# A change to a kernel

A Trainium2 kernel in raw Bass. Each change is traced through the code before it is run; then its result is given, and at the end why.

## The inputs

From the reference program:

~~~python
D_MODEL = 1024
BATCH = 1
SEQ = 1024
DEPTH = 1
CHUNK = 64
N_META = 16
N_SB_HEADS = 8
SB_HEAD_DIM = 64
SB_WIDTH = N_SB_HEADS * SB_HEAD_DIM
CONV_CHANNELS = 512
CONV_KERNEL = 31
MIX_WIDTH = SB_WIDTH + CONV_CHANNELS
IN_COLS = 3 * SB_WIDTH + 2 * CONV_CHANNELS
D_FF = ((8 * D_MODEL // 3 + 255) // 256) * 256
QUERY_BLOCK = 128
EPS = 1e-6
kernel_name = "hybrid_stickbreak_conformer_conv_block"
_drawn_inputs = setup_inputs
def setup_inputs(seed: int = 0) -> dict:
    key = jax.random.key(seed)
    ks = jax.random.split(key, 16)
    f32 = jnp.float32
    nrm = lambda k, shape, s: jax.random.normal(k, shape, f32) * s
    return {
        "x": jax.random.normal(ks[0], (BATCH, SEQ, D_MODEL), f32),
        "meta_tokens": nrm(ks[1], (N_META, D_MODEL), 1.0),
        "mix_norm_g": 1.0 + nrm(ks[2], (DEPTH, D_MODEL), 0.02),
        "w_in": nrm(ks[3], (DEPTH, D_MODEL, IN_COLS), D_MODEL ** -0.5),
        "conv_dw_w": nrm(ks[4], (DEPTH, CONV_KERNEL, CONV_CHANNELS), CONV_KERNEL ** -0.5),
        "conv_dw_b": nrm(ks[5], (DEPTH, CONV_CHANNELS), 0.02),
        "conv_ln_g": 1.0 + nrm(ks[6], (DEPTH, CONV_CHANNELS), 0.02),
        "conv_ln_b": nrm(ks[7], (DEPTH, CONV_CHANNELS), 0.02),
        "w_out": nrm(ks[8], (DEPTH, MIX_WIDTH, D_MODEL), MIX_WIDTH ** -0.5),
        "ffn_norm_g": 1.0 + nrm(ks[9], (DEPTH, D_MODEL), 0.02),
        "w_gate": nrm(ks[10], (DEPTH, D_MODEL, D_FF), D_MODEL ** -0.5),
        "w_up": nrm(ks[11], (DEPTH, D_MODEL, D_FF), D_MODEL ** -0.5),
        "w_down": nrm(ks[12], (DEPTH, D_FF, D_MODEL), D_FF ** -0.5),
        "final_norm_g": 1.0 + nrm(ks[13], (D_MODEL,), 0.02),
    }
def setup_inputs(seed=0):
    import zlib
    import numpy as np
    out = dict(_drawn_inputs(seed))
    spreads = {}
    factors = {'mix_norm_g': 4.137,
     'conv_dw_b': 3.813,
     'conv_ln_g': 15.863,
     'conv_ln_b': 36.056,
     'ffn_norm_g': 4.37,
     'final_norm_g': 20.543}
    for name, (base, spread) in spreads.items():
        noise = np.random.default_rng([zlib.crc32(name.encode()), seed]).standard_normal(out[name].shape)
        drawn = base * np.exp(spread * noise) if base else spread * noise
        out[name] = __import__('jax').numpy.asarray(drawn.astype(out[name].dtype))
    for name, factor in factors.items():
        out[name] = (out[name] * factor).astype(out[name].dtype)
    return out
~~~

## The kernel

This version passes the check below. Parts that the changes do not touch are left out, as marked.

~~~python
import math
from contextlib import ExitStack
import concourse.bass as bass
from concourse import mybir
F32 = mybir.dt.float32
F32R = mybir.dt.float32r
BF16 = mybir.dt.bfloat16
ALU = mybir.AluOpType
ACT = mybir.ActivationFunctionType
P = 128
BANK = 512
PASSES = ((0, 0), (0, 1), (1, 0))
def hybrid_block(nc, x, meta_tokens, mix_norm_g, w_in, conv_dw_w, conv_dw_b, conv_ln_g, conv_ln_b,
                 w_out, ffn_norm_g, w_gate, w_up, w_down, final_norm_g, out, v_dram):
    D = x.shape[2]
    L = x.shape[1]
    META = meta_tokens.shape[0]
    T = META + L
    KD = D // P
    TILES = L // P
    CONV_K, CH = conv_dw_w.shape[1], conv_dw_w.shape[2]
    FF = w_gate.shape[2]
    CHUNKS = FF // P // 2
    SB = w_out.shape[1] - CH
    DH = 64
    PAIRS = SB // (2 * DH)
    KB = T // P + 1
    PAD = CONV_K - 1 - META
# ... lines 29 to 40 left out
    UNITS = [(h, i) for h in range(2) for i in range(TILES)]
# ... lines 42 to 53 left out
        for _, i in UNITS:
            c.append(c[-1] + len(f(i)))
        return c
    CZ, CT = counted(z_chunks), counted(t_banks)
    NZ, NT, NU, NG = CZ[-1], CT[-1], len(UNITS), len(UNITS) // 4
    assert NZ % 2 == 0 and NT % 4 == 0
    GROUPS = ([("k", g) for g in range(3)] + [("q", g) for g in range(2)]
              + [("cg", g) for g in range(3)] + [("ca", g) for g in range(3)])
    FIRST = 5
    DVE_G = {("k", g): g for g in range(3)} | {("q", g): 3 + g for g in range(2)} | {("ca", g): 5 + g for g in range(3)}
    NP = CONV_K + 3
    ctx = ExitStack()
    with ctx:
        def sem(name):
            return ctx.enter_context(nc.semaphore(name))
        def region(name, size, *stages):
            found = []
            for tensors in stages:
                with ExitStack() as stack:
                    for n, shape, dt in tensors:
                        found.append(stack.enter_context(nc.sbuf_tensor(n, shape, dt)))
            ctx.enter_context(nc.sbuf_tensor(name, [P, size], F32))
            return found
        (hn_hi, hn_lo, wo_hi, wo_lo, gu1_hi, gu1_lo, wd_hi, wd_lo, wd_raw, act_hi, act_lo, sil, prod) = region(
            "region1", 2 * KD * T,
            [("hn_hi", [P, KD, T], F32R), ("hn_lo", [P, KD, T], F32R)],
            [("wo_hi", [P, KD, D], F32R), ("wo_lo", [P, KD, D], F32R)],
            [("gu1_hi", [P, 2, KD, P], F32R), ("gu1_lo", [P, 2, KD, P], F32R),
             ("wd_hi", [P, 2, D], F32R), ("wd_lo", [P, 2, D], F32R), ("wd_raw", [P, 2, D], F32),
# ... lines 83 to 91 left out
        (wv_hi, wv_lo, mix) = region(
            "region3", KD * L,
            [("wv_hi", [P, KD, SB], F32R), ("wv_lo", [P, KD, SB], F32R)],
            [("mix", [P, TILES, KD, P], F32)])
        (wp_hi, wp_lo, ms_hi, ms_lo, xn2, g2b, ost, gfb) = region(
            "region4", 4 * KD * P,
            [("wp_hi", [P, 2, KD, P], F32R), ("wp_lo", [P, 2, KD, P], F32R)],
            [("ms_hi", [P, 2, 4, P], F32R), ("ms_lo", [P, 2, 4, P], F32R), ("xn2", [P, D], F32),
             ("g2b", [P, D], F32)],
            [("ost", [P, 2, D], F32), ("gfb", [P, D], F32)])
        (par_nat, u_pad, u_next, acc, gu0_hi, gu0_lo) = region(
            "region5", PAD + 2 * T + 2 * L,
            [("par_nat", [NP, CH], F32)],
            [("u_pad", [P, PAD + T], F32), ("u_next", [P, T], F32), ("acc", [P, 2, L], F32)],
            [("gu0_hi", [P, 2, KD, P], F32R), ("gu0_lo", [P, 2, KD, P], F32R)])
        def keep(name, shape, dt):
            return ctx.enter_context(nc.sbuf_tensor(name, shape, dt))
# ... lines 109 to 114 left out
        par = keep("par", [P, 4, NP], F32)
        parp = keep("parp", [P, NP], F32)
        half = keep("half", [P, 1], F32)
        sumsq = keep("sumsq", [P, 3 * (TILES + 1)], F32)
        var = keep("var", [P, 3 * (TILES + 1)], F32)
        rstd = keep("rstd", [P, 3 * (TILES + 1)], F32)
# ... lines 121 to 131 left out
        xt_ready, xhi_ready, xlo_ready = sem("xt_ready"), sem("xhi_ready"), sem("xlo_ready")
# ... lines 133 to 136 left out
        pj_ready, pj_free_dve, pj_free_act = sem("pj_ready"), sem("pj_free_dve"), sem("pj_free_act")
        pj_hi = sem("pj_hi")
        k_dup, v_loaded, v_zeroed = sem("k_dup"), sem("v_loaded"), sem("v_zeroed")
        u_zeroed, u_ready, conv_step = sem("u_zeroed"), sem("u_ready"), sem("conv_step")
        z_ready, z_free, scanned, w_ready = sem("z_ready"), sem("z_free"), sem("scanned"), sem("w_ready")
        tail_zeroed, t_ready, t_copied, pv_used, pv_evac = sem("tail_zeroed"), sem("t_ready"), sem("t_copied"), sem("pv_used"), sem("pv_evac")
        ln_t, ln_stat, ln_agg, ln_var_s, ln_rstd_s, ln_norm = sem("ln_t"), sem("ln_stat"), sem("ln_agg"), sem("ln_var_s"), sem("ln_rstd_s"), sem("ln_norm")
        ln_back, ln_silu, ms_hi_s, ms_lo_s, ms_used = sem("ln_back"), sem("ln_silu"), sem("ms_hi_s"), sem("ms_lo_s"), sem("ms_used")
        wo_ready, h_ready = sem("wo_ready"), sem("h_ready")
        xres_loaded = [sem("xres_loaded0"), sem("xres_loaded1")]
        h_sumsq, h_var, h_rstd, hn_ready = sem("h_sumsq"), sem("h_var"), sem("h_rstd"), sem("hn_ready")
        ht_ready, hhi_ready, hlo_ready = sem("ht_ready"), sem("hhi_ready"), sem("hlo_ready")
        wd_loaded, dhi_done, dlo_done = sem("wd_loaded"), sem("dhi_done"), sem("dlo_done")
        g_ready, u_ready2, silu_done, prod_done = sem("g_ready"), sem("u_ready2"), sem("silu_done"), sem("prod_done")
# ... lines 151 to 156 stand in the diff
        CH_WO = CH_LOOP + 4 * (PAIRS - 1)
        CH_GU = CH_WO + KD
        def pj_bank(kind, g):
            return PJ + GROUPS.index((kind, g)) % 2
        def pj_count(kind, g, p):
            return 6 + 11 * p + GROUPS.index((kind, g)) + 1
        def used_up(kind, p):
            return pj_ready, pj_count(kind, 1 if kind == "q" else 2, p)
# ... lines 165 to 173 left out
        def _(sp):
# ... lines 175 to 208 left out
            sp.wait_ge(v_stored[0], 16 * 5)
            sp.wait_ge(v_stored[1], 16 * 4)
            sp.wait_ge(v_zeroed, 1)
            def pair_loads(p, more):
                if more:
                    load_tile(CH_LOOP + 4 * p, 0, w_in_t, CG0 + P * (p + 1))
                    load_tile(CH_LOOP + 4 * p + 1, 1, w_in_t, CA0 + P * (p + 1))
# ... lines 216 to 222 stand in the diff
                sp.dma_start(vs[0:T - FB * P, FB, :], v_dram[FB * P:T, bass.ds(P * p, P)]).then_inc(v_loaded, 16)
                sp.wait_ge(pj_free_dve, 3 + 8 * p + 3)
                sp.dma_start(kd[DH:2 * DH, :, :, :].bitcast(F32), kd[0:DH, :, :, :].bitcast(F32)).then_inc(k_dup, 16)
                if more:
# ... lines 227 to 237 left out
            for i in range(TILES):
                sp.wait_ge(ms_lo_s, 2 * i + 2)
                sp.dma_start(mix[:, i, :, :].rearrange("p k t -> p (k t)"),
                             x[0, i * P:(i + 1) * P, :]).then_inc(xres_loaded[i % 2], 16)
            sp.wait_ge(wo_ready, 2 * TILES)
            sp.wait_ge(ht_ready, TILES)
            sp.dma_start(gfb[:, :], final_norm_g.partition_broadcast(P)).then_inc(gf_loaded, 16)
            def ffn_loads(c, more):
# ... lines 246 to 252 stand in the diff
                    load_tile(CH_GU + 2 * f + 5, 1, w_up_t, P * (f + 2))
            with sp.Fori(0, CHUNKS - 1) as c:
                ffn_loads(c, True)
            ffn_loads(CHUNKS - 1, False)
            for i in range(TILES):
                sp.wait_ge(o_ready, i + 1)
                sp.dma_start(out[0, i * P:(i + 1) * P, :], ost[:, i % 2, :]).then_inc(o_stored[i % 2], 16)
            for s in o_stored:
# ... lines 261 to 266 stand in the diff
            pool.memset(half[:, :], -0.5).then_inc(consts, 1)
            pool.memset(ones[:, :], 1.0).then_inc(consts, 1)
            pool.memset(zeros[:, :], 0.0).then_inc(consts, 1)
            pool.wait_ge(consts, 6)
            pool.affine_select(out=ident[:, :], in_=ident[:, :], compare_op=ALU.not_equal, fill=1.0,
                               base=0, pattern=[[-1, P]], channel_multiplier=1).then_inc(consts, 1)
            pool.affine_select(out=ident_bf[:, :], in_=ident_bf[:, :], compare_op=ALU.not_equal, fill=1.0,
                               base=0, pattern=[[-1, P]], channel_multiplier=1).then_inc(consts, 1)
            pool.affine_select(out=mask_bf[:, :], in_=mask_bf[:, :], compare_op=ALU.is_ge, fill=0.0,
                               base=0, pattern=[[1, P]], channel_multiplier=-1).then_inc(consts, 1)
            def root(src, v, dst, scale, ready, n, v_sem, r_sem):
                pool.wait_ge(ready, n)
                pool.tensor_scalar(v, src, scale, EPS, ALU.mult, ALU.add).then_inc(v_sem, 1)
                pool.wait_ge(v_sem, n)
                rows = src.shape[0]
                pool.tensor_tensor(dst, v, half[0:rows, :], ALU.pow).then_inc(r_sem, 1)
# ... lines 283 to 285 left out
            def lo(j, slot, dst, hi):
                pool.wait_ge(whi_done, j + 1)
                pool.tensor_tensor(dst, raw[:, slot, :], hi.bitcast(F32), ALU.subtract).then_inc(wlo_done, 1)
            def wp(t, slot):
                return t[:, slot, :, :].rearrange("p k c -> p (k c)")
# ... lines 291 to 293 left out
            x_root(1)
            for t in range(2, TILES + 1):
# ... lines 296 to 305 stand in the diff
            pool.memset(vs[:, KB - 1, :], 0.0).then_inc(v_zeroed, 1)
            def pair(p, more):
                if more:
# ... lines 309 to 316 stand in the diff
                        for m in (2, 3):
                            lo(CH_LOOP + 4 * p + m, m % 2, wp(wp_lo, m % 2), wp(wp_hi, m % 2))
# ... lines 319 to 326 stand in the diff
                pool.wait_ge(ln_agg, i + 1)
# ... lines 328 to 339 stand in the diff
                    lo(CH_GU + 2 * f + 2 + n, n, wp(gu1_lo, n), wp(gu1_hi, n))
                if more:
                    for n in range(2):
                        lo(CH_GU + 2 * f + 4 + n, n, wp(gu0_lo, n), wp(gu0_hi, n))
                pool.wait_ge(dhi_done, c + 1)
                pool.tensor_tensor(wd_lo[:, :, :], wd_raw[:, :, :], wd_hi[:, :, :].bitcast(F32), ALU.subtract).then_inc(dlo_done, 1)
# ... lines 346 to 352 left out
        def _(act):
            def hi(j, slot, dst, wait=None):
                if wait:
                    act.wait_ge(*wait)
                act.wait_ge(raw_loaded[slot], 8 * (j - slot) + 16)
                act.activation(dst, raw[:, slot, :], ACT.Copy).then_inc(whi_done, 1)
            def wp(slot):
                return wp_hi[:, slot, :, :].rearrange("p k c -> p (k c)")
# ... lines 361 to 374 left out
            def copy_v(b):
                act.wait_ge(v_ready, b + 1)
                if b >= 2:
                    act.wait_ge(v_stored[b % 2], 16 * (b // 2))
                act.activation(v_stage[:, b % 2, :], ps[:, PV + b % 2, :], ACT.Copy).then_inc(v_copied, 1)
                act.wait_ge(v_copied, b + 1)
                if b < T // P:
                    act.dma_start(v_dram[b * P:(b + 1) * P, :], v_stage[:, b % 2, :]).then_inc(v_stored[b % 2], 16)
# ... lines 383 to 388 stand in the diff
                if t < 4:
                    j = t
                    hi(j, j % 2, wv_hi[:, 2 * j:2 * j + 2, :].rearrange("p k c -> p (k c)"))
# ... lines 392 to 394 left out
                if t == 7:
                    hi(CH_CG0, 0, wp(0))
                if t == 8:
# ... lines 398 to 411 stand in the diff
            act.wait_ge(v_stored[1], 16 * 4)
            act.wait_ge(xlo_ready, TILES + 1)
            def split_hi(kind, g, p):
# ... lines 415 to 483 stand in the diff
                act.wait_ge(ln_back, i + 1)
                for c in range(4):
                    act.activation(mix[:, i, 4 + c, :], ps[:, Z + 1, c * P:(c + 1) * P], ACT.Silu,
                                   bias=par[:, c, CONV_K + 2:CONV_K + 3],
                                   scale=par[:, c, CONV_K + 1:CONV_K + 2]).then_inc(ln_silu, 1)
            def mix_hi(i, part):
                if i and part == 0:
                    act.wait_ge(ms_used, i)
                if i and part == 1:
                    act.wait_ge(wo_ready, 2 * i)
                if part:
                    act.wait_ge(ln_silu, 4 * (i + 1))
                act.activation(ms_hi[:, part, :, :], mix[:, i, 4 * part:4 * part + 4, :], ACT.Copy).then_inc(ms_hi_s, 1)
            def square_h(i):
                act.wait_ge(h_ready, 2 * (i + 1))
                if i:
                    act.wait_ge(ht_ready, i)
                act.activation(xn2[:, :], mix[:, i, :, :].rearrange("p k t -> p (k t)"), ACT.Square,
                               accum_out=sumsq[:, TILES + 1 + i:TILES + 2 + i]).then_inc(h_sumsq, 1)
            def evac_h(i):
# ... lines 504 to 522 stand in the diff
                hi(j, n, dst[:, n, :, :].rearrange("p k c -> p (k c)"), wait)
            def silu(f):
                for tg in range(2):
                    act.wait_ge(g_ready, 2 * f + tg + 1)
                    act.wait_ge(prod_done, 2 * f)
                    act.activation(sil[:, tg * BANK:(tg + 1) * BANK], ps[:, PJ + tg, :], ACT.Silu).then_inc(silu_done, 1)
# ... lines 529 to 549 left out
            for i in range(TILES):
                act.wait_ge(d_added, 16 * (CHUNKS - 1) + 2 * (i + 1))
                if i == 0:
                    act.wait_ge(hlo_ready, TILES)
                if i >= 2:
                    act.wait_ge(o_stored[i % 2], 16 * (i // 2))
                act.activation(ost[:, i % 2, :], mix[:, i, :, :].rearrange("p k t -> p (k t)"), ACT.Square,
# ... lines 557 to 562 stand in the diff
            def norm_x(t):
                r = META if t == 0 else P
# ... lines 565 to 567 left out
                dve.scalar_tensor_tensor(out=xnorm[0:r, t % 2, :], in0=xin[0:r, t % 2, :], scalar=rstd[0:r, t:t + 1],
                                         in1=g1b[0:r, :], op0=ALU.mult, op1=ALU.mult).then_inc(xn_ready, 1)
# ... lines 570 to 586 left out
                dve.tensor_tensor(u_next[:, c0:c0 + n], ps[:, pj_bank("ca", g), 0:n], u_next[:, c0:c0 + n],
                                  ALU.mult).then_inc(pj_free_dve, 1)
            def split_lo(kind, g, p):
                c0, n = tok(kind, g)
                order = DVE_G[kind, g]
                for h in range(2):
                    dve.wait_ge(pj_hi, 10 * p + 2 * order + h + 1)
                    src = ps[DH * h:DH * h + DH, pj_bank(kind, g), 0:n]
                    if kind == "k":
                        dst, high = kd[0:DH, h, 1, c0:c0 + n], kd[0:DH, h, 0, c0:c0 + n]
                    else:
# ... lines 598 to 647 stand in the diff
                pair(p, True)
            pair(PAIRS - 1, False)
# ... lines 650 to 659 left out
            def mix_lo(i, part):
                dve.wait_ge(ms_hi_s, 2 * i + part + 1)
                dve.tensor_tensor(ms_lo[:, part, :, :], mix[:, i, 4 * part:4 * part + 4, :],
                                  ms_hi[:, part, :, :].bitcast(F32), ALU.subtract).then_inc(ms_lo_s, 1)
            def residual(i):
                dve.wait_ge(xres_loaded[i % 2], 16 * (i // 2 + 1))
                hrow = mix[:, i, :, :].rearrange("p k t -> p (k t)")
                for dh in range(2):
                    dve.wait_ge(wo_ready, 2 * i + dh + 1)
                    c = slice(dh * BANK, (dh + 1) * BANK)
                    dve.tensor_tensor(hrow[:, c], ps[:, (PJ, PV)[i % 2] + dh, :], hrow[:, c], ALU.add).then_inc(h_ready, 1)
            def norm_h(i):
# ... lines 672 to 675 left out
                dve.scalar_tensor_tensor(out=xn2[:, :], in0=mix[:, i, :, :].rearrange("p k t -> p (k t)"),
                                         scalar=rstd[:, n:n + 1], in1=g2b[:, :], op0=ALU.mult, op1=ALU.mult).then_inc(hn_ready, 1)
            def lo_h(i):
                dve.wait_ge(hhi_ready, i + 1)
                dve.tensor_tensor(hn2_lo[:, :, i * P:(i + 1) * P],
                                  ps[:, TB:TB + 2, :].rearrange("p b (k t) -> p (b k) t", k=4),
                                  hn2_hi[:, :, i * P:(i + 1) * P].bitcast(F32), ALU.subtract).then_inc(hlo_ready, 1)
# ... lines 683 to 701 stand in the diff
                for tg in range(2):
                    c = slice(tg * BANK, (tg + 1) * BANK)
                    dve.wait_ge(silu_done, 2 * f + tg + 1)
                    dve.wait_ge(u_ready2, 2 * f + tg + 1)
                    dve.wait_ge(act_lo_s, f)
                    dve.tensor_tensor(prod[:, c], sil[:, c], ps[:, Z + tg, :], ALU.mult).then_inc(prod_done, 1)
# ... lines 708 to 739 left out
            for i in range(TILES):
                for dh in range(2):
# ... lines 742 to 746 left out
                    dve.tensor_tensor(hrow, ps[:, TB + n % 4, :], hrow, ALU.add).then_inc(d_added, 1)
                if i:
                    norm_out(i - 1)
# ... lines 750 to 755 stand in the diff
                last = pe.transpose(ps[:, PJ, c * NP:(c + 1) * NP], par_nat[:, c * P:(c + 1) * P], ident[0:NP, 0:NP])
# ... lines 757 to 767 left out
            def project_v(b):
                c0 = min(b * P, T - P)
                if b == 0:
                    pe.wait_ge(wlo_done, 4)
                pe.wait_ge(xlo_ready, min(b + 2, TILES + 1))
                if b >= 2:
                    pe.wait_ge(v_copied, b - 1)
                hn, wv = (hn_hi, hn_lo), (wv_hi, wv_lo)
                for k in range(KD):
                    for s, m in PASSES:
                        last = pe.matmul(ps[:, PV + b % 2, :], hn[s][:, k, c0:c0 + P], wv[m][:, k, :],
                                         start=(k == 0 and s == m == 0), stop=(k == KD - 1 and s == 1))
# ... lines 780 to 789 stand in the diff
                    waits = []
                    if g == 0:
# ... lines 792 to 795 left out
                        waits.append((wlo_done, n + 1))
                    if idx >= 2:
                        before = GROUPS[idx - 2]
                        if loop or idx - 2 >= FIRST:
                            waits.append(freed(*before, p))
                    else:
# ... lines 802 to 807 stand in the diff
                        pe.wait_ge(*w)
                    w_, hn = (wp_hi, wp_lo), (hn_hi, hn_lo)
                    for k in range(KD):
                        for s, m in PASSES:
                            last = pe.matmul(ps[:, pj_bank(kind, g), 0:n], w_[s][:, slot, k, :], hn[m][:, k, c0:c0 + n],
# ... lines 813 to 829 stand in the diff
                                             stop=(part == 1 and c0 + used <= d0))
                        lo, hi = max(d0, c0), c0 + used
                        if hi > lo:
                            last = pe.matmul(ps[:, Z + m % 2, lo - c0:hi - c0], ident_bf[:, :],
                                             mask_bf[:, lo - d0:hi - d0], start=False, stop=True)
                        last.then_inc(z_ready, 1)
                def transpose_w(n, banks):
                    h, i = UNITS[n]
                    for b in banks:
                        m = CT[n] + b
                        if b == 0:
# ... lines 841 to 847 stand in the diff
                        last.then_inc(t_ready, 1)
                def attend(n):
# ... lines 850 to 868 stand in the diff
                    if n < NU:
# ... lines 870 to 875 left out
            with pe.Fori(0, PAIRS - 1) as p:
                pair(p, True)
# ... lines 878 to 884 stand in the diff
                    last = pe.transpose(ps[:, Z, c * P:(c + 1) * P], mix[:, i, 4 + c, :], ident[:, :])
# ... lines 886 to 892 left out
            def w_out_part(i, part):
                if i == 0 and part == 0:
                    pe.wait_ge(wlo_done, CH_WO + KD)
                if i >= 2 and part == 0:
                    pe.wait_ge(h_ready, 2 * (i - 1))
                pe.wait_ge(ms_lo_s, 2 * i + part + 1)
                ms, wo = (ms_hi, ms_lo), (wo_hi, wo_lo)
                for dh in range(2):
                    for k in range(4):
                        for s, m in PASSES:
                            last = pe.matmul(ps[:, (PJ, PV)[i % 2] + dh, :], ms[s][:, part, k, :],
                                             wo[m][:, 4 * part + k, dh * BANK:(dh + 1) * BANK],
                                             start=(part == 0 and k == 0 and s == m == 0),
                                             stop=(part == 1 and k == 3 and s == 1))
                    if part:
                        last.then_inc(wo_ready, 1)
                if not part:
                    last.then_inc(ms_used, 1)
            def transpose_h(i):
                pe.wait_ge(hn_ready, i + 1)
                pe.wait_ge(hlo_ready, i)
                for k in range(KD):
                    last = pe.transpose(ps[:, TB + k // 4, (k % 4) * P:(k % 4 + 1) * P],
# ... lines 916 to 936 stand in the diff
                        for k in range(KD):
                            for s, m in PASSES:
                                last = pe.matmul(ps[:, bank, :], w_[s][:, n, k, :],
                                                 hn2[m][:, k, tg * BANK:(tg + 1) * BANK],
                                                 start=(k == 0 and s == m == 0), stop=(k == KD - 1 and s == 1))
# ... lines 942 to 948 stand in the diff
                        n = 2 * i + dh
                        if not (first and n < 4):
                            pe.wait_ge(d_added, 16 * c + n - 3)
                        for t in range(2):
                            for s, m in PASSES:
                                last = pe.matmul(ps[:, TB + n % 4, :], a[s][:, t, i * P:(i + 1) * P],
# ... lines 955 to 963 stand in the diff
            gate_up(3, 1)
            with pe.Fori(2, CHUNKS) as c:
                gate_up(2 * c, 0)
# ... lines 967 to 971 left out
def kernel(**inputs):
# ... lines 973 to 977 left out
    for name in _INS:
        a = np.ascontiguousarray(inputs[name])
        arrays[f"in_{name}"] = a
        args.append(nc.dram_tensor(f"in_{name}", a.shape, mybir.dt.from_np(a.dtype), kind="ExternalInput").ap())
# ... lines 982 to 989 left out
~~~

## The check

Each version is built for the chip and then run in the instruction-level simulator with its race detector on. The run must end, and the outputs must be finite and agree with the reference within bounds. A version can fail by a data race, a semaphore race, a deadlock, NaN or inf, wrong values, a read of memory that it has not written, or a refusal by the build. The simulator fills memory that was never written with NaN and refuses most reads of bytes that still belong to an earlier tile. The race detector takes semaphore waits and drains, with what follows from them, as order. Queue order serves between TensorE's matmuls and transposes, except in the row-tile case below; on another engine it does not order a compute instruction's write after an earlier compute instruction's read, whatever the distance. It also counts as data races, when nothing orders them, two engines on one PSUM bank and 32-partition quadrant, reads included; two matmuls from different row tiles of one tiling mode into one bank and quadrant; and two Pool instructions in which different Q7 cores both read or both write the same 16 partitions, the cores being counted from each operand's start partition. A wait on an engine's compute instruction covers its earlier compute instructions. Most reads of SBUF or PSUM bytes last written under another tensor's name are refused, padding included.

## Change 1, to the kernel above

~~~diff
--- before.py
+++ after.py
@@ -151,6 +151,10 @@
         act_hi_s, act_lo_s, d_ready, d_added = sem("act_hi_s"), sem("act_lo_s"), sem("d_ready"), sem("d_added")
         o_sumsq, o_var, o_rstd, o_ready = sem("o_sumsq"), sem("o_var"), sem("o_rstd"), sem("o_ready")
         o_stored = [sem("o_stored0"), sem("o_stored1")]
+        def past(n):
+            return n + 1
+        HELD_BACK = 2
+        EARLY = 15
         block = ctx.enter_context(nc.Block())
         CH_V, CH_CG0, CH_CA0, CH_K0, CH_Q0 = 0, 4, 5, 6, 7
         CH_LOOP = 8
@@ -216,7 +220,7 @@
                 else:
                     for k in range(2):
                         load_chunk(CH_WO + k, raw[:, k, :], w_out_t[:, k, :], k)
-                sp.wait_ge(pv_used, NT * p)
+                sp.wait_ge(pv_used, past(NT * p))
                 FB = T // P
                 sp.dma_start(vs[:, 0:FB, :], v_dram[0:FB * P, bass.ds(P * p, P)].rearrange(
                     "(b p) c -> p b c", p=P)).then_inc(v_loaded, 16)
@@ -246,7 +250,7 @@
                 f = 2 * c
                 load_tile(CH_GU + 2 * f + 2, 0, w_gate_t, P * (f + 1))
                 load_tile(CH_GU + 2 * f + 3, 1, w_up_t, P * (f + 1))
-                sp.wait_ge(dlo_done, c)
+                sp.wait_ge(dlo_done, past(c))
                 sp.dma_start(wd_raw[:, :, :], w_down_t[:, bass.ds(f, 2), :]).then_inc(wd_loaded, 16)
                 if more:
                     load_tile(CH_GU + 2 * f + 4, 0, w_gate_t, P * (f + 2))
@@ -261,6 +265,7 @@
                 sp.wait_ge(s, 16 * TILES // 2)
         @block.gpsimd
         def _(pool):
+            pool.sem_inc(dlo_done, 1)
             pool.memset(ident[:, :], 0.0).then_inc(consts, 1)
             pool.memset(ident_bf[:, :], 0.0).then_inc(consts, 1)
             pool.memset(mask_bf[:, :], -1e30).then_inc(consts, 1)
@@ -296,10 +301,12 @@
                 if t < 6:
                     lo(t - 2, t % 2, wv(wv_lo, t - 2), wv(wv_hi, t - 2))
                 x_root(t)
-            for j in (CH_CG0, CH_CA0, CH_K0, CH_Q0):
+            for j in (CH_CG0, CH_CA0):
                 lo(j, j % 2, wp(wp_lo, j % 2), wp(wp_hi, j % 2))
             pool.wait_ge(par_ready, 1)
             pool.memset(u_pad[:, 0:PAD], 0.0).then_inc(u_zeroed, 1)
+            for j in (CH_K0, CH_Q0):
+                lo(j, j % 2, wp(wp_lo, j % 2), wp(wp_hi, j % 2))
             pool.wait_ge(xlo_ready, TILES + 1)
             pool.wait_ge(v_stored[0], 16 * 5)
             pool.wait_ge(v_stored[1], 16 * 4)
@@ -309,8 +316,11 @@
                     for n in range(2):
                         lo(CH_LOOP + 4 * p + n, n, wp(wp_lo, n), wp(wp_hi, n))
                 for n, (h, i) in enumerate(UNITS):
+                    if not more and n in (3, 11):
+                        for k in range(0, 6) if n == 3 else range(6, KD):
+                            lo(CH_WO + k, k % 2, wo_lo[:, k, :], wo_hi[:, k, :])
                     if i < 3:
-                        pool.wait_ge(t_ready, NT * p + (CT[n - 2] if n >= 3 else 0))
+                        pool.wait_ge(t_ready, past(NT * p + (CT[n - 2] if n >= 3 else 0)))
                         zero = zeros[:, :].broadcast_to([P, KB * P - width(i)])
                         pool.tensor_tensor(wbeta[:, n % 3, width(i):KB * P], zero, zero, ALU.mult).then_inc(tail_zeroed, 1)
                     if i == 2 and h == 0 and more:
@@ -319,8 +329,6 @@
             with pool.Fori(0, PAIRS - 1) as p:
                 pair(p, True)
             pair(PAIRS - 1, False)
-            for k in range(KD):
-                lo(CH_WO + k, k % 2, wo_lo[:, k, :], wo_hi[:, k, :])
             for n in range(2):
                 lo(CH_GU + n, n, wp(gu0_lo, n), wp(gu0_hi, n))
             for i in range(TILES):
@@ -328,12 +336,13 @@
                 pool.tensor_scalar(ln_var[:, i:i + 1], bn2[:, 2 * i + 1:2 * i + 2], 1.0, EPS, ALU.mult, ALU.add).then_inc(ln_var_s, 1)
                 pool.wait_ge(ln_var_s, i + 1)
                 pool.tensor_tensor(ln_rstd[:, i:i + 1], ln_var[:, i:i + 1], half[:, :], ALU.pow).then_inc(ln_rstd_s, 1)
-                if i >= 1:
-                    h_root = TILES + i
+                if i >= 2:
+                    h_root = TILES + i - 1
                     root(sumsq[:, h_root:h_root + 1], var[:, h_root:h_root + 1], rstd[:, h_root:h_root + 1],
-                         1.0 / D, h_sumsq, i, h_var, h_rstd)
-            n = 2 * TILES
-            root(sumsq[:, n:n + 1], var[:, n:n + 1], rstd[:, n:n + 1], 1.0 / D, h_sumsq, TILES, h_var, h_rstd)
+                         1.0 / D, h_sumsq, i - 1, h_var, h_rstd)
+            for i in range(TILES - 1, TILES + 1):
+                n = TILES + i
+                root(sumsq[:, n:n + 1], var[:, n:n + 1], rstd[:, n:n + 1], 1.0 / D, h_sumsq, i, h_var, h_rstd)
             def ffn(c, more):
                 f = 2 * c
                 for n in range(2):
@@ -383,6 +392,8 @@
                 else:
                     n = T - b * P
                     act.dma_start(v_dram[b * P:T, :], v_stage[P - n:P, b % 2, :]).then_inc(v_stored[b % 2], 16)
+            for s in (z_free, t_copied, pv_evac):
+                act.sem_inc(s, 1)
             square_x(0)
             square_x(1)
             for t in range(TILES + 1):
@@ -398,14 +409,21 @@
                     hi(CH_CA0, 1, wp(1))
                 if t >= 3:
                     copy_v(t - 3)
-            for b in range(TILES - 2, TILES + 1):
-                copy_v(b)
             def sigmoid_gate(p):
                 for g, (c0, n) in enumerate(ALL_TOKENS):
                     act.wait_ge(pj_ready, pj_count("cg", g, p))
                     act.activation(u_next[:, c0:c0 + n], ps[:, pj_bank("cg", g), 0:n], ACT.Sigmoid).then_inc(pj_free_act, 1)
+            def conv_input(p):
+                act.wait_ge(conv_step, past((CONV_K + 1) * p))
+                act.wait_ge(pj_free_dve, 3 + 8 * p)
+                act.activation(parp[:, :], par[:, bass.ds(p, 1), :].rearrange("p a c -> p (a c)"), ACT.Copy).then_inc(u_ready, 1)
+                act.activation(u_pad[:, PAD:PAD + T], u_next[:, :], ACT.Copy).then_inc(u_ready, 1)
             act.wait_ge(par_ready, 1)
             sigmoid_gate(-1)
+            act.wait_ge(u_zeroed, 1)
+            conv_input(0)
+            for b in range(TILES - 2, TILES + 1):
+                copy_v(b)
             hi(CH_K0, 0, wp(0), used_up("cg", -1))
             hi(CH_Q0, 1, wp(1), used_up("ca", -1))
             act.wait_ge(v_stored[0], 16 * 5)
@@ -415,69 +433,66 @@
                 c0, n = tok(kind, g)
                 act.wait_ge(pj_ready, pj_count(kind, g, p))
                 if g == 0:
-                    act.wait_ge(z_ready, NZ * p)
+                    act.wait_ge(z_ready, past(NZ * p))
                 for h in range(2):
                     dst = kd[0:DH, h, 0, c0:c0 + n] if kind == "k" else qst[0:DH, h, g * BANK:(g + 1) * BANK]
                     act.activation(dst, ps[DH * h:DH * h + DH, pj_bank(kind, g), 0:n], ACT.Copy).then_inc(pj_hi, 1)
             def pair(p, more):
-                act.wait_ge(conv_step, (CONV_K + 1) * p)
-                act.wait_ge(pj_free_dve, 3 + 8 * p)
-                act.wait_ge(u_zeroed, 1)
-                act.activation(parp[:, :], par[:, bass.ds(p, 1), :].rearrange("p a c -> p (a c)"), ACT.Copy).then_inc(u_ready, 1)
-                act.activation(u_pad[:, PAD:PAD + T], u_next[:, :], ACT.Copy).then_inc(u_ready, 1)
                 for g in range(3):
                     split_hi("k", g, p)
                 if more:
                     hi(CH_LOOP + 4 * p, 0, wp(0), used_up("k", p))
-                for g in range(2):
-                    split_hi("q", g, p)
+                split_hi("q", 0, p)
                 if more:
+                    split_hi("q", 1, p)
                     hi(CH_LOOP + 4 * p + 1, 1, wp(1), used_up("q", p))
                     act.wait_ge(u_ready, 2 * p + 2)
                     sigmoid_gate(p)
                     hi(CH_LOOP + 4 * p + 2, 0, wp(0), used_up("cg", p))
                 def sigmoids(n):
                     h, i = UNITS[n]
-                    act.wait_ge(t_ready, NT * p + (CT[n - 2] if n >= 3 else 0))
+                    act.wait_ge(t_ready, past(NT * p + (CT[n - 2] if n >= 3 else 0)))
                     chunks = z_chunks(i)
                     for c, (c0, _, used) in enumerate(chunks):
                         m = CZ[n] + c
-                        act.wait_ge(z_ready, NZ * p + m + 1)
+                        act.wait_ge(z_ready, past(NZ * p + m + 1))
                         zp = ps[:, Z + m % 2, 0:used]
                         act.activation(gq[:, n % 3, c0:c0 + used], zp, ACT.Sigmoid, scale=-SCALE)
                         act.activation(wbeta[:, n % 3, c0:c0 + used], zp, ACT.Sigmoid, scale=SCALE).then_inc(z_free, 1)
                 def copy_t(n):
                     for b, blocks in enumerate(t_banks(UNITS[n][1])):
                         m = CT[n] + b
-                        act.wait_ge(t_ready, NT * p + m + 1)
-                        act.wait_ge(pv_used, NT * p + max(m - 3, 0))
+                        act.wait_ge(t_ready, past(NT * p + m + 1))
+                        act.wait_ge(pv_used, past(NT * p + max(m - 3, 0)))
                         c = len(blocks) * P
                         act.activation(w_t[:, m % 4, 0:len(blocks), :].rearrange("p b t -> p (b t)"),
                                        ps[:, TB + m % 2, 0:c], ACT.Copy).then_inc(t_copied, 1)
                 def evac_attention(g):
                     h = g // 2
-                    act.wait_ge(pv_used, NT * p + CT[4 * g + 4])
+                    act.wait_ge(pv_used, past(NT * p + CT[4 * g + 4]))
                     act.activation(mix[DH * h:DH * h + DH, 4 * (g % 2):4 * (g % 2) + 4, bass.ds(p, 1), :].rearrange("p i a t -> p i (a t)"),
                                    ps[DH * h:DH * h + DH, PV + g % 2, :].rearrange("p (i t) -> p i t", i=4),
                                    ACT.Copy).then_inc(pv_evac, 1)
                 sigmoids(0)
                 sigmoids(1)
-                if more:
-                    hi(CH_LOOP + 4 * p + 3, 1, wp(1), used_up("ca", p))
+                if not more:
+                    split_hi("q", 1, p)
                 for n in range(NU):
                     if n + 2 < NU:
                         sigmoids(n + 2)
                     copy_t(n)
+                    if n == 0 and more:
+                        conv_input(p + 1)
+                        hi(CH_LOOP + 4 * p + 3, 1, wp(1), used_up("ca", p))
                     if n % 4 == 0 and n:
                         evac_attention(n // 4 - 1)
-                    if not more and n >= NU - KD:
-                        k = n - (NU - KD)
-                        hi(CH_WO + k, k % 2, wo_hi[:, k, :], used_up("q", p))
+                    if not more and n < KD:
+                        hi(CH_WO + n, n % 2, wo_hi[:, n, :], used_up("q", p))
                 evac_attention(NG - 1)
             with act.Fori(0, PAIRS - 1) as p:
                 pair(p, True)
             pair(PAIRS - 1, False)
-            act.wait_ge(conv_step, (CONV_K + 1) * PAIRS)
+            act.wait_ge(conv_step, past((CONV_K + 1) * PAIRS))
             for n in range(2):
                 hi(CH_GU + n, n, gu0_hi[:, n, :, :].rearrange("p k c -> p (k c)"))
             def ln_silu_of(i):
@@ -504,19 +519,19 @@
                 act.wait_ge(ht_ready, i + 1)
                 act.activation(hn2_hi[:, :, i * P:(i + 1) * P],
                                ps[:, TB:TB + 2, :].rearrange("p b (k t) -> p (b k) t", k=4), ACT.Copy).then_inc(hhi_ready, 1)
-            act.wait_ge(pv_evac, NG * PAIRS)
+            act.wait_ge(pv_evac, past(NG * PAIRS))
             mix_hi(0, 0)
-            ln_silu_of(0)
-            mix_hi(0, 1)
             for i in range(TILES):
+                if i >= 2:
+                    evac_h(i - 2)
+                ln_silu_of(i)
+                mix_hi(i, 1)
+                if i >= 1:
+                    square_h(i - 1)
                 if i + 1 < TILES:
                     mix_hi(i + 1, 0)
-                    ln_silu_of(i + 1)
-                if i >= 1:
-                    evac_h(i - 1)
-                if i + 1 < TILES:
-                    mix_hi(i + 1, 1)
-                square_h(i)
+            evac_h(TILES - 2)
+            square_h(TILES - 1)
             evac_h(TILES - 1)
             act.wait_ge(wo_ready, 2 * TILES)
             def ffn_hi(j, n, dst, wait):
@@ -557,6 +572,7 @@
                                accum_out=sumsq[:, 2 * TILES + 1 + i:2 * TILES + 2 + i]).then_inc(o_sumsq, 1)
         @block.vector
         def _(dve):
+            dve.sem_inc(conv_step, 1)
             dve.wait_ge(consts, 6)
             dve.wait_ge(par_t, 1)
             dve.tensor_copy(par[:, :, :], ps[:, PJ, 0:4 * NP].rearrange("p (c n) -> p c n", c=4)).then_inc(par_ready, 1)
@@ -598,50 +614,59 @@
                         dst, high = qst[DH:2 * DH, h, g * BANK:(g + 1) * BANK], qst[0:DH, h, g * BANK:(g + 1) * BANK]
                     last = dve.tensor_tensor(dst, src, high.bitcast(F32), ALU.subtract)
                 last.then_inc(pj_free_dve, 1)
+            def tap(p, j):
+                base = (CONV_K + 1) * p
+                if j == 0:
+                    dve.wait_ge(u_ready, 2 * p + 2)
+                    dve.tensor_scalar(acc[:, 0, :], u_pad[:, 0:L], parp[:, 0:1], parp[:, CONV_K:CONV_K + 1],
+                                      ALU.mult, ALU.add).then_inc(conv_step, 1)
+                elif j == 1:
+                    dve.tensor_scalar(acc[:, 1, :], u_pad[:, 1:1 + L], parp[:, 1:2], None, ALU.mult).then_inc(conv_step, 1)
+                elif j < CONV_K:
+                    dve.wait_ge(conv_step, past(base + j - 1))
+                    dve.scalar_tensor_tensor(out=acc[:, j % 2, :], in0=u_pad[:, j:j + L], scalar=parp[:, j:j + 1],
+                                             in1=acc[:, j % 2, :], op0=ALU.mult, op1=ALU.add).then_inc(conv_step, 1)
+                else:
+                    dve.wait_ge(conv_step, past(base + CONV_K))
+                    dve.tensor_tensor(mix[:, :, bass.ds(4 + p, 1), :].rearrange("p i a t -> p i (a t)"),
+                                      acc[:, 0, :].rearrange("p (i t) -> p i t", i=TILES),
+                                      acc[:, 1, :].rearrange("p (i t) -> p i t", i=TILES), ALU.add).then_inc(conv_step, 1)
+            def some_taps(p, taps, n):
+                for _ in range(n):
+                    if taps:
+                        tap(p, taps.pop(0))
             for g in range(3):
                 glu(g, -1)
+            for j in range(EARLY):
+                tap(0, j)
             def pair(p, more):
-                def tap(j):
-                    base = (CONV_K + 1) * p
-                    if j == 0:
-                        dve.wait_ge(u_ready, 2 * p + 2)
-                        dve.tensor_scalar(acc[:, 0, :], u_pad[:, 0:L], parp[:, 0:1], parp[:, CONV_K:CONV_K + 1],
-                                          ALU.mult, ALU.add).then_inc(conv_step, 1)
-                    elif j == 1:
-                        dve.tensor_scalar(acc[:, 1, :], u_pad[:, 1:1 + L], parp[:, 1:2], None, ALU.mult).then_inc(conv_step, 1)
-                    elif j < CONV_K:
-                        dve.wait_ge(conv_step, base + j - 1)
-                        dve.scalar_tensor_tensor(out=acc[:, j % 2, :], in0=u_pad[:, j:j + L], scalar=parp[:, j:j + 1],
-                                                 in1=acc[:, j % 2, :], op0=ALU.mult, op1=ALU.add).then_inc(conv_step, 1)
-                    else:
-                        dve.wait_ge(conv_step, base + CONV_K)
-                        dve.tensor_tensor(mix[:, :, bass.ds(4 + p, 1), :].rearrange("p i a t -> p i (a t)"),
-                                          acc[:, 0, :].rearrange("p (i t) -> p i t", i=TILES),
-                                          acc[:, 1, :].rearrange("p (i t) -> p i t", i=TILES), ALU.add).then_inc(conv_step, 1)
-                taps = iter(range(CONV_K + 1))
-                def some_taps(n):
-                    for _ in range(n):
-                        j = next(taps, None)
-                        if j is not None:
-                            tap(j)
-                for kind, g in GROUPS if more else GROUPS[:FIRST]:
-                    some_taps(3)
+                def evac(kind, g):
                     if kind in "kq":
                         split_lo(kind, g, p)
                     elif kind == "ca":
                         glu(g, p)
+                rest = list(range(EARLY, CONV_K + 1))
+                groups = GROUPS if more else GROUPS[:FIRST]
+                for kind, g in groups[:-1]:
+                    some_taps(p, rest, 2)
+                    evac(kind, g)
+                early = list(range(EARLY))
                 for n, (h, i) in enumerate(UNITS):
                     w = width(i)
-                    if not more:
-                        some_taps(2)
-                    dve.wait_ge(z_free, NZ * p + CZ[n + 1])
+                    dve.wait_ge(z_free, past(NZ * p + CZ[n + 1]))
                     dve.tensor_tensor_scan(out=gq[:, n % 3, 0:w][:, ::-1],
                                            data0=gq[:, n % 3, 0:w][:, ::-1], data1=ones_row(w),
                                            initial=1.0, op0=ALU.mult, op1=ALU.mult).then_inc(scanned, 1)
                     dve.wait_ge(scanned, NU * p + n + 1)
                     dve.tensor_tensor(wbeta[:, n % 3, 0:w - 1], wbeta[:, n % 3, 0:w - 1], gq[:, n % 3, 1:w],
                                       ALU.mult).then_inc(w_ready, 1)
-                some_taps(CONV_K)
+                    if n == 0:
+                        evac(*groups[-1])
+                    elif more:
+                        some_taps(p + 1, early, 1)
+                    else:
+                        some_taps(p, rest, 1)
+                some_taps(p, rest, CONV_K)
             def ones_row(w):
                 return ones[:, 0:1].broadcast_to([P, w])
             with dve.Fori(0, PAIRS - 1) as p:
@@ -683,19 +708,20 @@
             ln_stats(0)
             mix_lo(0, 0)
             ln_normalise(0)
-            mix_lo(0, 1)
             for i in range(TILES):
+                if i >= 1:
+                    residual(i - 1)
+                if i >= 2:
+                    lo_h(i - 2)
+                mix_lo(i, 1)
                 if i + 1 < TILES:
                     ln_stats(i + 1)
                     ln_normalise(i + 1)
                     mix_lo(i + 1, 0)
                 if i >= 1:
                     norm_h(i - 1)
-                if i + 1 < TILES:
-                    mix_lo(i + 1, 1)
-                if i >= 1:
-                    lo_h(i - 1)
-                residual(i)
+            residual(TILES - 1)
+            lo_h(TILES - 2)
             norm_h(TILES - 1)
             lo_h(TILES - 1)
             def products(f):
@@ -750,6 +776,8 @@
             norm_out(TILES - 1)
         @block.tensor
         def _(pe):
+            for s in (z_ready, t_ready, pv_used):
+                pe.sem_inc(s, 1)
             pe.wait_ge(consts, 9)
             pe.wait_ge(par_loaded, 64)
             for c in range(4):
@@ -780,10 +808,8 @@
                 last.then_inc(v_ready, 1)
             for t in range(TILES + 1):
                 transpose_x(t)
-                if t >= 2:
+                if t >= 2 and t < TILES:
                     project_v(t - 2)
-            for b in range(TILES - 1, TILES + 1):
-                project_v(b)
             def groups(p, which, loop):
                 for kind, g in which:
                     idx = GROUPS.index((kind, g))
@@ -802,6 +828,7 @@
                         waits.append(freed(*GROUPS[9 + (idx + 1) % 2], p - 1))
                     if not loop and idx == FIRST:
                         waits.append((par_ready, 1))
+                        waits.append((xlo_ready, TILES + 1))
                     slot = 0 if kind in ("k", "cg") else 1
                     c0, n = tok(kind, g)
                     for w in waits:
@@ -813,17 +840,21 @@
                                              start=(k == 0 and s == m == 0), stop=(k == KD - 1 and s == 1))
                     last.then_inc(pj_ready, 1)
             groups(-1, GROUPS[FIRST:], False)
+            for b in range(TILES - 2, TILES + 1):
+                project_v(b)
             def pair(p, more):
-                groups(p, GROUPS if more else GROUPS[:FIRST], True)
+                todo = GROUPS if more else GROUPS[:FIRST]
+                groups(p, todo[:-1], True)
                 def scores(n):
                     h, i = UNITS[n]
                     if n == 0:
                         pe.wait_ge(k_dup, 16 * (p + 1))
-                        pe.wait_ge(pj_free_dve, 3 + 8 * p + 5)
+                    if i % 4 == 0 and h == 0:
+                        pe.wait_ge(pj_free_dve, 3 + 8 * p + 4 + i // 4)
                     d0 = META + i * P
                     for c, (c0, cols, used) in enumerate(z_chunks(i)):
                         m = CZ[n] + c
-                        pe.wait_ge(z_free, NZ * p + max(m - 1, 0))
+                        pe.wait_ge(z_free, past(NZ * p + max(m - 1, 0)))
                         for part in range(2):
                             last = pe.matmul(ps[:, Z + m % 2, 0:cols], qst[:, h, i * P:(i + 1) * P],
                                              kd[:, h, part, c0:c0 + cols], start=(part == 0),
@@ -841,7 +872,7 @@
                             pe.wait_ge(w_ready, NU * p + n + 1)
                             if i < 3:
                                 pe.wait_ge(tail_zeroed, 6 * p + 3 * h + i + 1)
-                        pe.wait_ge(t_copied, NT * p + max(m - 1, 0))
+                        pe.wait_ge(t_copied, past(NT * p + max(m - 1, 0)))
                         for j, kb in enumerate(t_banks(i)[b]):
                             last = pe.transpose(ps[:, TB + m % 2, j * P:(j + 1) * P],
                                                 wbeta[:, n % 3, kb * P:(kb + 1) * P], ident[:, :])
@@ -850,19 +881,20 @@
                     h, i = UNITS[n]
                     g = n // 4
                     if n % 4 == 0:
-                        pe.wait_ge(pv_evac, NG * p + max(g - 1, 0))
+                        pe.wait_ge(pv_evac, past(NG * p + max(g - 1, 0)))
                     if n == 0:
                         pe.wait_ge(v_loaded, 32 * (p + 1))
                     for b, blocks in enumerate(t_banks(i)):
                         m = CT[n] + b
-                        pe.wait_ge(t_copied, NT * p + m + 1)
+                        pe.wait_ge(t_copied, past(NT * p + m + 1))
                         for j, kb in enumerate(blocks):
                             last = pe.matmul(ps[DH * h:DH * h + DH, PV + g % 2, (i % 4) * P:(i % 4 + 1) * P],
                                              vs[:, kb, DH * h:DH * h + DH], w_t[:, m % 4, j, :],
                                              start=(kb == 0), stop=(kb == i + 1))
                         last.then_inc(pv_used, 1)
-                scores(0)
-                scores(1)
+                for n in range(HELD_BACK):
+                    scores(n)
+                groups(p, todo[-1:], True)
                 for n in range(NU + 1):
                     if n + 2 < NU:
                         scores(n + 2)
@@ -878,7 +910,7 @@
             pair(PAIRS - 1, False)
             def ln_forward(i):
                 if i == 0:
-                    pe.wait_ge(conv_step, (CONV_K + 1) * PAIRS)
+                    pe.wait_ge(conv_step, past((CONV_K + 1) * PAIRS))
                 else:
                     pe.wait_ge(ln_norm, i)
                 for c in range(4):
@@ -916,21 +948,24 @@
                                         xn2[:, k * P:(k + 1) * P], ident[:, :])
                 last.then_inc(ht_ready, 1)
             ln_forward(0)
+            w_out_part(0, 0)
             ln_backward(0)
             for i in range(TILES):
                 if i + 1 < TILES:
                     ln_forward(i + 1)
-                w_out_part(i, 0)
+                if i:
+                    w_out_part(i, 0)
+                w_out_part(i, 1)
+                if i >= 1:
+                    transpose_h(i - 1)
                 if i + 1 < TILES:
                     ln_backward(i + 1)
-                if i >= 1:
-                    transpose_h(i - 1)
-                w_out_part(i, 1)
-            transpose_h(TILES - 1)
-            def gate_up(f, slot):
+            def gate_up(f, slot, before_second=None):
                 hn2 = (hn2_hi, hn2_lo)
                 pe.wait_ge(wlo_done, CH_GU + 2 * f + 2)
                 for tg in range(2):
+                    if tg and before_second:
+                        before_second()
                     for n, (bank, s_, free) in enumerate(((PJ + tg, g_ready, silu_done), (Z + tg, u_ready2, prod_done))):
                         pe.wait_ge(free, 2 * f)
                         w_ = (gu_hi[slot], gu_lo[slot])
@@ -942,7 +977,7 @@
                         last.then_inc(s_, 1)
             def down(c, first):
                 pe.wait_ge(act_lo_s, 2 * c + 2)
-                pe.wait_ge(dlo_done, c + 1)
+                pe.wait_ge(dlo_done, past(c + 1))
                 a, w_ = (act_hi, act_lo), (wd_hi, wd_lo)
                 for i in range(TILES):
                     for dh in range(2):
@@ -955,9 +990,11 @@
                                                  w_[m][:, t, dh * BANK:(dh + 1) * BANK],
                                                  start=(t == 0 and s == m == 0), stop=(t == 1 and s == 1))
                         last.then_inc(d_ready, 1)
-            pe.wait_ge(hlo_ready, TILES)
-            pe.wait_ge(h_ready, 2 * TILES)
-            gate_up(0, 0)
+            def last_tile():
+                transpose_h(TILES - 1)
+                pe.wait_ge(hlo_ready, TILES)
+            pe.wait_ge(hlo_ready, TILES // 2)
+            gate_up(0, 0, last_tile)
             gate_up(1, 1)
             gate_up(2, 0)
             down(0, True)
~~~

### Trace

1. Hunks in order.
- `past(n)=n+1`, `HELD_BACK=2`, `EARLY=15` are added.
- SP: waits on `pv_used` and `dlo_done` become `past(...)`.
- Pool: `sem_inc(dlo_done,1)`; the u_pad memset moves ahead of `lo(CH_K0)` and `lo(CH_Q0)`; the `wo_lo` work moves into units 3 and 11 of the last pair; the h roots run one tile later.
- ACT: seeds z_free, t_copied, pv_evac; adds `conv_input`; copy_v(6..8) run later; q1 moves in the last pair; `hi(CH_WO+n)` runs at n=0..7; LN/output loop is reordered.
- DVE: seeds conv_step; 15 early taps; last group evacuated after unit 0; LN loop is reordered.
- PE: seeds z_ready, t_ready, pv_used; project_v(6..8) follow the first gate groups; last group follows scores(1); LN loop is reordered; the last h transpose sits inside gate_up(0).

2. Do seeds and shifted waits match? Seeded: dlo_done, z_free, t_copied, pv_evac, conv_step, z_ready, t_ready, pv_used. Every printed wait on these carries `past`: SP (pv_used, dlo_done), Pool t_ready, ACT, DVE z_free and conv_step, PE z_free, t_copied, pv_evac, conv_step, dlo_done. Each seed is the first instruction on the engine that makes the later increments, or on ACT precedes them all, so a wait for value n+1 still means n real completions. `scanned`, `w_ready` and `dhi_done` are unseeded and unshifted. Left-out lines may hold other waits; nothing printed points to one.

3. Startup. PE runs project_v(0..5), then the six gate groups, then project_v(6..8). Do the groups read hn before tile 8 is split? The added `waits.append((xlo_ready, TILES + 1))` at idx FIRST covers all. CG0 and CA0 weights come from Pool's two `lo` calls right after its t loop. ACT's `conv_input(0)` waits `u_zeroed`; Pool issues it before `lo(CH_K0)`, whose `hi` ACT does only later. In the old Pool order that would have been a cycle; the move removes it. project_v(6) needs v_copied 5, given by copy_v(4) in ACT's t loop; project_v(7) needs copy_v(6), which ACT reaches after conv_input. No cycle.

4. mix shares region3 with wv. Can a tap write mix while project_v(8) reads wv? The early taps 0..14 write only acc. Tap 31 of pair 0 is the seventeenth of `rest`, inside the ninth group, after evac("k",0), which follows pj_hi, then pj_ready of a PE group issued after project_v(8). A wait on a PE compute instruction covers its earlier compute instructions. Closed.

5. Tap arithmetic. Rest = 32-15 = 17. With `more`, ten groups give 20 slots, so pair p's taps end before the units. Units 1..15 give 15 early taps of p+1, exactly EARLY. In the last pair four groups give 8 and 9 remain for units 1..9. Total is 128, plus seed 129 = `past(32*4)`. Tap j waits 32p+j: seed, 32p, and taps 0..j-2 plus one more make 32p+j, so tap j-2 (same acc half) is complete. Tap 31 waits 32p+32: taps 0..30.

6. Does tap 0 of pair p+1 overwrite acc under tap 31's read? On DVE queue order does not serve. Tap 0 waits `u_ready, 2(p+1)+2`, made by conv_input(p+1) after `conv_step, past(32(p+1))`; that includes tap 31. The same wait protects u_pad and parp. For u_next, conv_input waits pj_free_dve 3+8(p+1), i.e. glu(2,p); the next sigmoid_gate waits u_ready. Closed.

7. Cycle in unit 0? ACT: sigmoids 0, 1, 2, copy_t(0), conv_input(p+1). That needs glu(2,p), which DVE does after unit 0's scan, which needs only z_free of unit 0. glu needs PE's ca2, issued after scores(1), which needs z_free only of the previous pair. sigmoids(2) needs scores(2), after ca2. DVE's tap(p+1,0) at unit 1 waits conv_input, already reachable. Pool at unit 2 waits `hi` of chunk +3, which ACT issues right after; unit 0's tail zero came earlier. No cycle.

8. Query halves. scores(0) waits pj_free_dve 3+8p+4: k0,k1,k2,q0. scores(4), h=0, waits +5: q1. h=1 comes later. In the last pair q1 is projected after scores(1), ACT splits it after sigmoids(1), DVE after unit 0; PE reaches scores(4) at n=2. The q1 writes touch columns 512..1023, while scores(2),(3) read below 512. The previous pair's reads are closed by `z_ready, past(NZ*p)` at g==0.

9. wo weights. wo_hi lies over hn_hi. `hi(CH_WO+n, ..., used_up("q", p))` waits for q1 of the last pair, the last reader of hn. Raw slots: chunk 2's load presumably needs wlo of chunk 0 (load_chunk is left out); Pool is at n=3 by then, after unit 2's wait for past(NT*p) alone. Pool does 0..5 while ACT runs n=0..5; those units need no tail beyond unit 2. Chunks 6 and 7 need lo 4 and 5, done. Pool then zeroes units 8..10 and does 6, 7 at n=11. Tail_zeroed order is kept.

10. LN/output loop, trip i=3. ACT: evac_h(1), ln_silu(3), mix_hi(3,1), square_h(2), mix_hi(4,0). DVE: residual(2), lo_h(1), mix_lo(3,1), ln_stats(4), ln_normalise(4), mix_lo(4,0), norm_h(2). PE: ln_forward(4), w_out(3,0), w_out(3,1), transpose_h(2), ln_backward(4). square_h(2) needs h_ready 6 from residual(2), which needs wo_ready 6 of trip 2, and ht_ready 2 from trip 2. norm_h(2) needs root 3, which Pool does at its i=4, after ln_agg 5 from ln_stats(4), earlier on DVE. ln_rstd 5 comes first in that Pool trip. mix_hi(4,0) needs ms_used 4 from w_out(3,0). All are reachable. Counts ms_hi_s and ms_lo_s stay 2i+part+1.

11. Ends. Trip 0: w_out(0,0) needs ms_lo_s 1 and wlo_done of the wo chunks; DVE's mix_lo(0,0) precedes ln_normalise(0), and ACT's mix_hi(0,0) precedes ln_silu. Tail: Pool roots 7 and 8 follow its loop (roots 1..6). DVE residual(7), lo_h(6), norm_h(7), lo_h(7) match ACT evac_h(6), square_h(7), evac_h(7).

12. Bank Z+1: ln_backward(i+1) overwrites what silu(i) reads. PE's w_out(i,1) waited ms_lo_s 2i+2, which follows mix_hi(i,1), which waited ln_silu 4(i+1). This also puts ln_normalise(i+1) after ln_back(i), since mix_lo(i,1) precedes it.

13. gate_up(0) lost `h_ready, 2*TILES`. Its first half writes PJ and Z. PJ was last read by residual(6); transpose_h(6) waited hn_ready 7, and norm_h(6) follows residual(6) on DVE. Z: mix_lo(7,1), waited as ms_lo_s 16, is later than ln_normalise(7). hn2 columns 0..511 are tiles 0..3, `hlo_ready, TILES // 2` = 4. Before the second half, transpose_h(7) waits hn_ready 8 and hlo_ready 7, then PE waits hlo_ready 8. hn_ready 8 also covers residual(7)'s PV reads before down(0). The Trainium skill's PSUM page asks for a guard by bank and quadrant; each bank here has one.

14. Can the tail deadlock? gate_up(0)'s first half waits nothing from silu or products (free at 0), and gu0 weights were prepared before the LN loop after conv_step 129. SP's later loads wait ht_ready 8, given inside gate_up(0). gate_up(1) comes after that.

15. Weighing: no printed line leaves a conflict, miscount or cycle. The riskiest new access is the early tap 0 overwriting acc for the next pair; `act.wait_ge(conv_step, past((CONV_K + 1) * p))` with tap 0's u_ready wait closes it. Remaining doubt lies in left-out waits on seeded semaphores. The forecast is a pass.

Verdict before the run: it passes the check (chance of passing: 83 in 100).

### Result

The version passed the check.

## Why change 1 passed

A near version failed with a data race:

~~~text
RaceCondition: Single-core race (core 0)
READ(hn_lo) without proper synchronization with prior op WRITE(hn_lo) which is DVE instruction #18, but this READ is only synchronized with DVE instructions through #17.
Prior Instruction I-1610 : DVE TensorTensor wait:S[xhi_ready]>=8 out=[dt.float32r@hn_lo_set+784:[[8320, 128], [1040, 8], [1, 128]]] in=[dt.float32@ps_set+1024:[[4096, 128], [1, 1024]], dt.float32@hn_hi_set+784:[[8320, 128], [1040, 8], [1, 128]]] op=AluOpType.subtract  update:S[xlo_ready]++1
[cut]
~~~

From that version to this one:

~~~diff
--- before.py
+++ after.py
@@ -302,8 +302,10 @@
                     lo(t - 2, t % 2, wv(wv_lo, t - 2), wv(wv_hi, t - 2))
                 x_root(t)
-            for j in (CH_CG0, CH_CA0, CH_K0, CH_Q0):
+            for j in (CH_CG0, CH_CA0):
                 lo(j, j % 2, wp(wp_lo, j % 2), wp(wp_hi, j % 2))
             pool.wait_ge(par_ready, 1)
             pool.memset(u_pad[:, 0:PAD], 0.0).then_inc(u_zeroed, 1)
+            for j in (CH_K0, CH_Q0):
+                lo(j, j % 2, wp(wp_lo, j % 2), wp(wp_hi, j % 2))
             pool.wait_ge(xlo_ready, TILES + 1)
             pool.wait_ge(v_stored[0], 16 * 5)
@@ -827,4 +829,5 @@
                     if not loop and idx == FIRST:
                         waits.append((par_ready, 1))
+                        waits.append((xlo_ready, TILES + 1))
                     slot = 0 if kind in ("k", "cg") else 1
                     c0, n = tok(kind, g)
~~~

The weakest place is the start of `groups(-1, GROUPS[FIRST:], False)`. The change lets PE reach these gate matmuls after only `project_v(0)` to `project_v(5)`. The last `xlo_ready` wait there is `min(b + 2, TILES + 1)`, which is 7 at b=5. The gate groups, however, read all 1040 token columns of `hn_hi` and `hn_lo`. Before the change, `project_v(7)` and `project_v(8)` ran first and waited for 9.

The line that keeps it right is `waits.append((xlo_ready, TILES + 1))` at idx FIRST.

The near version lacks it. It also lacks the move of the `u_pad` memset ahead of `lo(CH_K0)` and `lo(CH_Q0)` on Pool; that move orders no `hn_lo` access and instead removes the wait cycle that step 3 of the trace describes. The message names a write of `hn_lo` at column 784 = 16 + 6·128, which is x tile 7. That write follows `S[xhi_ready]>=8` and makes the eighth `xlo_ready` increment. The unsynchronised read was ordered only through DVE instruction #17, one short of #18. The reader is not named; it is likely a gate matmul whose columns reach 784. The rule comes from the check's text and the message: a read on another engine must be ordered by a semaphore after the write. The value 9 covers all nine DVE splits, and through them ACT's `hn_hi` writes.

The trace in hindsight. The forecast was right. Step 3 decided it, finding the added `xlo_ready` wait.

Step 3 is false in "project_v(7) needs copy_v(6)": it waits `v_copied` 6, met by copy_v(0) to copy_v(5), all in ACT's t loop; project_v(8) is the one that needs copy_v(6).

Step 5 is false in "taps 0..j-2 plus one more make 32p+j": 1 + 32p + (j-1) is already 32p+j, with nothing more.

Step 2 rested on waits left out, step 9 on `load_chunk`, and step 13 on the bank layout, for PV reads before `down(0)`. The pass settles these for the simulator; the chip was not run.

To carry over. When matmuls are moved ahead of other work on their queue, find which semaphore count the overtaken work had waited for and compare it with every column the moved matmuls read; where no wait still ahead of them covers those columns, the moved group needs a wait for them itself.
